# A change to a kernel

A Trainium2 kernel in raw Bass. Each change is traced through the code before it is run; then its result is given, and at the end why.

## The inputs

From the reference program:

~~~python
D_MODEL = 1024
BATCH = 1
SEQ = 256
DEPTH = 2
CHUNK = 64
Q_BLOCK = 128
PLE_DIM = 256
ROPE_THETA = 10000.0
EPS = 1e-6
MLA_HEADS = 8
MLA_NOPE_DIM = 64
MLA_ROPE_DIM = 32
MLA_QK_DIM = MLA_NOPE_DIM + MLA_ROPE_DIM
MLA_V_DIM = 64
MLA_Q_RANK = 256
MLA_KV_RANK = 128
DIFF_HEADS = 4
DIFF_HEAD_DIM = 64
DIFF_V_DIM = 2 * DIFF_HEAD_DIM
MIX_WIDTH = MLA_HEADS * MLA_V_DIM + DIFF_HEADS * DIFF_V_DIM
IN_SPLITS = (MLA_Q_RANK, MLA_KV_RANK, MLA_ROPE_DIM,
             DIFF_HEADS * 2 * DIFF_HEAD_DIM, DIFF_HEADS * 2 * DIFF_HEAD_DIM,
             DIFF_HEADS * DIFF_V_DIM)
IN_WIDTH = sum(IN_SPLITS)
N_GROUPS = 4
EXPERTS_PER_GROUP = 8
TOP_K_IN_GROUP = 2
EXPERT_FF = 256
kernel_name = "hymba_mla_diffattn_hier_moe_ple"
_drawn_inputs = setup_inputs
def setup_inputs(seed: int = 0) -> dict:
    key = jax.random.key(seed)
    ks = iter(jax.random.split(key, 40))
    f32 = jnp.float32
    def nrm(shape, scale):
        return jax.random.normal(next(ks), shape, f32) * scale
    def gain(shape):
        return 1.0 + 0.02 * jax.random.normal(next(ks), shape, f32)
    L, D = DEPTH, D_MODEL
    x = nrm((BATCH, SEQ, D), 1.0)
    p = nrm((DEPTH, BATCH, SEQ, PLE_DIM), 1.0)
    offset = jax.random.randint(next(ks), (BATCH, 1), 0, 64, dtype=jnp.int32) * CHUNK
    positions = (offset + jnp.arange(SEQ, dtype=jnp.int32)[None, :]).astype(jnp.int32)
    G, EP, F = N_GROUPS, EXPERTS_PER_GROUP, EXPERT_FF
    return {
        "x": x,
        "p": p,
        "positions": positions,
        "attn_norm": gain((L, D)),
        "w_in": nrm((L, D, IN_WIDTH), D ** -0.5),
        "q_a_norm": gain((L, MLA_Q_RANK)),
        "w_uq": nrm((L, MLA_Q_RANK, MLA_HEADS * MLA_QK_DIM), MLA_Q_RANK ** -0.5),
        "kv_a_norm": gain((L, MLA_KV_RANK)),
        "w_ukv": nrm((L, MLA_KV_RANK, MLA_HEADS * (MLA_NOPE_DIM + MLA_V_DIM)), MLA_KV_RANK ** -0.5),
        "mla_q_norm": gain((L, MLA_QK_DIM)),
        "mla_k_norm": gain((L, MLA_QK_DIM)),
        "diff_q_norm": gain((L, DIFF_HEAD_DIM)),
        "diff_k_norm": gain((L, DIFF_HEAD_DIM)),
        "lambda_q1": nrm((L, DIFF_HEAD_DIM), 0.1),
        "lambda_k1": nrm((L, DIFF_HEAD_DIM), 0.1),
        "lambda_q2": nrm((L, DIFF_HEAD_DIM), 0.1),
        "lambda_k2": nrm((L, DIFF_HEAD_DIM), 0.1),
        "diff_subln": gain((L, DIFF_V_DIM)),
        "w_out": nrm((L, MIX_WIDTH, D), MIX_WIDTH ** -0.5),
        "ffn_norm": gain((L, D)),
        "w_group": nrm((L, D, G), D ** -0.5),
        "b_group": nrm((L, G), 0.01),
        "w_router": nrm((L, D, G * EP), D ** -0.5),
        "b_router": nrm((L, G * EP), 0.01),
        "w_gate": nrm((L, G, EP, D, F), D ** -0.5),
        "w_up": nrm((L, G, EP, D, F), D ** -0.5),
        "w_down": nrm((L, G, EP, F, D), F ** -0.5),
        "ple_norm": gain((L, D)),
        "w_ple_gate": nrm((L, D, D), D ** -0.5),
        "w_ple_proj": nrm((L, PLE_DIM, D), PLE_DIM ** -0.5),
    }
def setup_inputs(seed=0):
    import zlib
    import numpy as np
    out = dict(_drawn_inputs(seed))
    spreads = {}
    factors = {'q_a_norm': 5.594,
     'kv_a_norm': 3.321,
     'mla_q_norm': 3.603,
     'mla_k_norm': 5.144,
     'b_group': 4.369,
     'b_router': 3.794,
     'ple_norm': 8.0}
    for name, (base, spread) in spreads.items():
        noise = np.random.default_rng([zlib.crc32(name.encode()), seed]).standard_normal(out[name].shape)
        drawn = base * np.exp(spread * noise) if base else spread * noise
        out[name] = __import__('jax').numpy.asarray(drawn.astype(out[name].dtype))
    for name, factor in factors.items():
        out[name] = (out[name] * factor).astype(out[name].dtype)
    return out
~~~

## The kernel

This version passes the check below. Parts that the changes do not touch are left out, as marked.

~~~python
import math
from contextlib import ExitStack
# ... lines 3 to 8 stand in the diff
AX = mybir.AxisListType
ds = bass.ds
P = 128
D = 1024
SEQ = 256
DEPTH = 2
TT = SEQ // P
KD = D // P
CHUNK = 64
EPS = 1e-6
PLE = 256
MH, NOPE, ROPE, MV = 8, 64, 32, 64
MQK = NOPE + ROPE
QR, KVR = 256, 128
DH, DHD = 4, 64
DV = 2 * DHD
MAPS = 2 * DH
SPLITS = [(0, 416), (416, 928), (928, 1440), (1440, 1952)]
NG, NEG, FF = 4, 8, 256
NE = NG * NEG
KF = FF // P
BLK = 64
# ... lines 31 to 39 stand in the diff
C_IOTA = C_MV + CHUNK
C_FM = C_IOTA + NSLOT
# ... lines 42 to 48 stand in the diff
TWO_PI_3 = 2.0 * math.pi - TWO_PI_1 - TWO_PI_2
ROUND = 12582912.0
PI = 3.1415925
def constants():
# ... lines 53 to 61 left out
    c[:, C_IOTA:C_IOTA + NSLOT] = np.arange(NSLOT)
    c[:, C_FM:C_FM + HB] = np.float32(10000.0) ** (-np.arange(0, ROPE, 2, dtype=np.float32) / ROPE)
# ... lines 64 to 72 stand in the diff
        kinds = [("z0", 2), ("z1", 2), ("z2", 2), ("z3", 2), ("uq", 1), ("ukv", 1), ("out0", 2), ("out1", 2)]
        kinds += [(("expert", e), 3) for e in range(NE)]
# ... lines 75 to 94 stand in the diff
T_BANK = (3, 4)
O_BANK = (1, 2)
DISP_BANK = (6, 7, 0, 1, 2, 3, 6, 7)
YT_BANK = (0, 1, 2, 3, 6, 7, 0, 1)
class Stage:
    def __init__(self, sem, n):
        self.sem, self.n = sem, n
    def at(self, layer, k=None):
        return self.sem, layer * self.n + (self.n if k is None else k)
def trunk_kernel(nc, x, p, positions, attn_norm, w_in, q_a_norm, w_uq, kv_a_norm, w_ukv, mla_q_norm,
# ... lines 105 to 107 left out
    with ExitStack() as ctx:
        def sb(name, shape, dt=F32):
            return ctx.enter_context(nc.sbuf_tensor(name, shape, dt))
        def sem(name):
            return ctx.enter_context(nc.semaphore(name))
        def stage(name, n):
            return Stage(sem(name), n)
        ctx.enter_context(nc.allow_non_contiguous_dma(reason="gains with one value per partition"))
        PS = ctx.enter_context(nc.psum_tensor("PS", [P, 8, CB], F32))
        ring = sb("ring", [P, RING * SLOT])
        cst = sb("cst", [P, NCONST])
# ... lines 119 to 131 left out
        g_diff = sb("g_diff", [P, DEPTH, 2, 2, DHD])
        bias = sb("bias", [P, DEPTH, NG + NE])
        w_rt = sb("w_rt", [P, DEPTH, KD, NG + NE])
# ... lines 135 to 141 stand in the diff
        trig_m = sb("trig_m", [P, 2, TT, 2, HB])
        trig_d = sb("trig_d", [P, 2, TT, 2, HD])
# ... lines 144 to 151 left out
        ods = sb("ods", [P, TT * DH])
        odr = sb("odr", [P, TT * DH])
# ... lines 154 to 160 stand in the diff
            v = area[:, used[0]:used[0] + n]
            used[0] += n
            assert used[0] <= AREA, used[0]
            return v
# ... lines 165 to 170 left out
        rtmp = part(1024)
# ... lines 172 to 186 left out
        ocat = sb("ocat", [P, TT, D])
        ocf = ocat[:, :, :].rearrange("p t n -> p (t n)")
# ... lines 189 to 203 left out
        used[0] = 0
        mTs = part(KD * (NSLOT + BLK)).rearrange("p (k s) -> p k s", k=KD)
        yTs = part(KD * (NSLOT + BLK)).rearrange("p (k s) -> p k s", k=KD)
# ... lines 207 to 231 stand in the diff
        one = {k: sem("one_" + k) for k in ("pow", "posf", "pTc0", "lamp", "lame", "ang", "sin", "trig", "gains")}
# ... lines 233 to 284 left out
        s_ctl = stage("ctl", 1)
# ... lines 286 to 288 left out
        s_Gc = stage("Gc", 1)
        s_disp = stage("disp", KD)
# ... lines 291 to 301 stand in the diff
        s_cmb = stage("cmb", 4)
        s_pp = stage("pp", 4)
        s_gt = stage("gt", 4)
        s_sg = stage("sg", 4)
        s_fin = stage("fin", 4)
        stored = sem("stored")
# ... lines 308 to 317 stand in the diff
            if idx < 4:
                a = 2 * (idx % 2)
# ... lines 320 to 338 stand in the diff
                    src = w_in[layer].rearrange("(p k) n -> p k n", k=KD)[:, :, a:b]
                    dst = slots(item, KD, b - a)
                elif kind == "uq":
                    src = w_uq[layer].rearrange("(p k) n -> p k n", k=2)
                    dst = slots(item, 2, MH * MQK)
                elif kind == "ukv":
                    src = w_ukv[layer]
                    dst = ring[:, s * SLOT:s * SLOT + 1024]
                elif kind[:3] == "out" or kind[:4] == "gate":
                    c = int(kind[-1])
                    w = w_out if kind[:3] == "out" else w_ple_gate
                    src = w[layer].rearrange("(p k) n -> p k n", k=KD)[:, :, c * CB:(c + 1) * CB]
                    dst = slots(item, KD, CB)
                else:
# ... lines 353 to 361 stand in the diff
                        dst = ring[:, s * SLOT:(s + 1) * SLOT]
                    else:
# ... lines 364 to 384 stand in the diff
                    sp.dma_start(out[0, t * P:(t + 1) * P, c * CB:(c + 1) * CB],
                                 h[:, t, c * CB:(c + 1) * CB]).then_inc(stored, 16)
            sp.wait_ge(stored, 16 * 2 * TT)
        @block.gpsimd
        def _(pool):
            chain = [0]
            s_chain = sem_pool
            def link(ins):
                chain[0] += 1
                ins.then_inc(s_chain, 1)
                pool.wait_ge(s_chain, chain[0])
            nc.gpsimd.memset(expo[:, :], -0.5).then_inc(one["pow"], 1)
            pool.wait_ge(one["pow"], 1)
            def root(dst, src, n, wait, done):
                pool.wait_ge(*wait)
                nc.gpsimd.tensor_tensor(dst, src, expo[:, 0:n], ALU.pow).then_inc(done.sem, 1)
            for l in range(DEPTH):
                root(rstd[:, :], mstat[:, :], TT, s_ms.at(l, 1), s_rs)
                pool.wait_ge(one["trig"], 6)
                pool.wait_ge(loaded["small"], 16 * N_SMALL)
# ... lines 405 to 443 left out
                pool.wait_ge(*s_hms.at(l, 5))
# ... lines 445 to 456 stand in the diff
                act.dma_start(dst, src).then_inc(loaded["small"], 16)
            for l in range(DEPTH):
# ... lines 459 to 481 left out
            def square_tiles(l, k):
                for t in range(TT):
                    if t == 0:
                        if k == 0 and l == 0:
                            act.wait_ge(loaded["x"], 32)
# ... lines 487 to 501 left out
            for l in range(DEPTH):
# ... lines 503 to 526 left out
                for t, b in enumerate((6, 0)):
# ... lines 528 to 532 left out
                    dst = qm[:, t, :].rearrange("p (b h n) -> p b h n", b=2, h=4)[:, :, :, 0:NOPE]
                    srcn = src.rearrange("p b (h n) -> p b h n", h=4)[:, :, :, 0:NOPE]
                    act.activation(dst, srcn, ACT.Copy).then_inc(s_qn.sem, 1)
                for t, b in enumerate((2, 4)):
# ... lines 537 to 540 left out
                    dst = junk.rearrange("p (t b h n) -> p t b h n", t=2, b=2, h=4)[:, t]
# ... lines 542 to 546 left out
                for j in range(6):
                    idx = 2 * j + 1
                    act.wait_ge(*s_hT.at(l, idx + 1))
                    rows, dst, gain = hT_dest(l, idx)
# ... lines 551 to 555 left out
                for m in range(16 + 1):
                    if m < 16:
# ... lines 558 to 560 left out
                        kind, hd = (0, m) if m < MAPS else (1, m - MAPS)
# ... lines 562 to 567 left out
                    if m >= 1 and (m - 1) % 2 == 1:
# ... lines 569 to 572 left out
                        act.activation(prT[:, 1, :], PS[:, 4, 0:384], ACT.Copy).then_inc(s_Ts.sem, 1)
# ... lines 574 to 585 left out
                for k in range(1, KD, 2):
                    act.wait_ge(*s_disp.at(l, k + 1))
# ... lines 588 to 600 stand in the diff
                square_tiles(l, 2)
# ... lines 602 to 607 left out
        def _(dve):
            chain = [0]
            def link(ins):
                chain[0] += 1
                ins.then_inc(sem_dve, 1)
# ... lines 613 to 624 stand in the diff
                    for cs in range(2):
                        ins = ts(ang[:, t, cs, :], freq, posf[:, t:t + 1], None, ALU.mult)
# ... lines 627 to 639 left out
                ts(red[:, :, :, :], red[:, :, :, :], PI, -PI, ALU.min, ALU.max).then_inc(one["ang"], 1)
            def rotary_tables():
                dve.wait_ge(one["sin"], 2)
                for dst, a, n in ((trig_m, 0, HB), (trig_d, HB, HD)):
                    cos, sin = trig_raw[:, :, 0, a:a + n], trig_raw[:, :, 1, a:a + n]
                    cp(dst[:, 0], cos.unsqueeze(2).broadcast_to([P, TT, 2, n])).then_inc(one["trig"], 1)
                    ts(dst[:, 1, :, 0, :], sin, -1.0, None, ALU.mult).then_inc(one["trig"], 1)
                    cp(dst[:, 1, :, 1, :], sin).then_inc(one["trig"], 1)
            def gains():
                dve.wait_ge(loaded["small"], 16 * N_SMALL)
                for l in range(DEPTH):
# ... lines 651 to 653 left out
                    for j in range(2):
                        link(tt(lamp[:, j, :], lamv[:, l, 2 * j, :], lamv[:, l, 2 * j + 1, :], ALU.mult))
                        red_(lams[:, l, j:j + 1], lamp[:, j, :], AX.X, ALU.add).then_inc(one["lamp"], 1)
                dve.wait_ge(one["lame"], 1)
# ... lines 658 to 661 left out
            def norm(l, k):
                dve.wait_ge(*s_sq_at(l, k))
                ts(mstat[:, :], ssh[:, :], 1.0 / D, EPS, ALU.mult, ALU.add).then_inc(s_ms.sem, 1)
                dve.wait_ge(*s_rs.at(l, k + 1))
                ts(hn[:, 1, :], h[:, 1, :], rstd[:, 1:2], None, ALU.mult).then_inc(s_hn1.sem, 1)
# ... lines 667 to 672 left out
            def head_ms(w, n):
                ts(ssq[:, w], ssq[:, w], 1.0 / n, EPS, ALU.mult, ALU.add).then_inc(s_hms.sem, 1)
# ... lines 675 to 684 left out
            for l in range(DEPTH):
                norm(l, 0)
# ... lines 687 to 695 stand in the diff
                ts(lms[:, TT:2 * TT], lss[:, TT:2 * TT], 1.0 / KVR, EPS, ALU.mult, ALU.add).then_inc(s_lms.sem, 1)
                link(cp(kr, bank(4, 2)[:, :, QR + KVR:QR + KVR + ROPE]))
                link(tt(krs[:, :, :], kr, kr, ALU.mult))
                red_(sskr[:, :], krs[:, :, :], AX.X, ALU.add).then_inc(s_kr.sem, 1)
# ... lines 700 to 717 left out
                ts(ckvT, PS[:, 5, 0:SEQ], g_ckv[:, l, 0:1], None, ALU.mult).then_inc(s_lTc.sem, 1)
# ... lines 719 to 732 left out
                for t, b in enumerate((6, 0)):
# ... lines 734 to 738 left out
                    dst = qm[:, t, :].rearrange("p (b h n) -> p b h n", b=2, h=4)[:, :, :, NOPE:MQK]
# ... lines 740 to 863 left out
                tt(R["dm"], R["m2"], R["m1"], ALU.subtract).then_inc(s_ra.sem, 1)
# ... lines 865 to 877 left out
                pos = PS[:, 5, 0:TT * NE].rearrange("p (t n) -> p t n", t=TT)
                for oh, t_, s in (("oh1", "t1", "s1"), ("oh2", "t2", "s2")):
                    link(tt(R[t_], R[oh], pos, ALU.mult))
                    link(red_(R[s], R[t_], AX.X, ALU.add))
                for t in range(TT):
                    link(ts(pdis[:, t, :], iota_slot, rt["s1"][:, t, :], None, ALU.is_equal))
# ... lines 884 to 897 stand in the diff
                    to = NE + 2 * NE * ((j + 1) % 2)
# ... lines 899 to 914 stand in the diff
                tt(GT, GT, gtmp, ALU.add).then_inc(s_GT.sem, 1)
# ... lines 916 to 931 stand in the diff
                for c in range(2):
# ... lines 933 to 948 left out
                dve.sem_inc(s_h.sem, 1)
        @block.tensor
        def _(pe):
            mm = nc.tensor.matmul
            def used():
                pe.drain().then_inc(weights_used, 1)
            def tr(dst, src, rows=P):
                return pe.transpose(dst, src, ident[0:rows, 0:rows] if rows < P else ident)
# ... lines 957 to 964 left out
            def aT_ready(l, n_):
# ... lines 966 to 977 stand in the diff
                transposed_pass(l, 0, hn)
                aT_ready(l, 0)
                for c, b in enumerate((4, 6, 0, 2)):
                    item = ITEM[l, f"z{c}"]
# ... lines 982 to 989 stand in the diff
                                     stop=(k == KD - 1))
# ... lines 991 to 1000 left out
                item = ITEM[l, "uq"]
# ... lines 1002 to 1012 left out
                item = ITEM[l, "ukv"]
# ... lines 1014 to 1101 left out
                for c in range(2):
                    item = ITEM[l, f"out{c}"]
# ... lines 1104 to 1129 left out
                mm(PS[:, 5, 3 * NE:4 * NE], ones, M1, start=False, stop=True).then_inc(s_pos.sem, 1)
                pe.wait_ge(*s_P.at(l))
                for k in range(KD):
                    if k >= 6:
                        pe.wait_ge(*(s_dv if k == 6 else s_da).at(l, 1))
# ... lines 1135 to 1140 stand in the diff
                for s in range(4):
                    for t in range(TT):
# ... lines 1143 to 1183 stand in the diff
                    s, half = j // 2, j % 2
                    for d in range(4):
                        ins = tr(PS[:, YT_BANK[j], d * P:(d + 1) * P], yTs[:, half * 4 + d, s * P:(s + 1) * P])
# ... lines 1187 to 1192 stand in the diff
                            ins = mm(bank(4 + 2 * c + t), G[:, s, t * P:(t + 1) * P], ys[:, s, c * CB:(c + 1) * CB],
                                     start=(s == 0), stop=(s == 3))
# ... lines 1195 to 1198 left out
                item = ITEM[l, "proj"]
                w = slots(item, 2, D)
                arrival(pe, item)
# ... lines 1202 to 1208 stand in the diff
                aT_ready(l, 3)
# ... lines 1210 to 1224 left out
def kernel(**inputs):
# ... lines 1226 to 1231 left out
    for name in _INS:
        a = _np.ascontiguousarray(inputs[name])
        arrays[f"in_{name}"] = a
        args.append(nc.dram_tensor(f"in_{name}", a.shape, _mybir.dt.from_np(a.dtype), kind="ExternalInput").ap())
    const = constants()
    arrays["in_const"] = const
    args.append(nc.dram_tensor("in_const", const.shape, _mybir.dt.float32, kind="ExternalInput").ap())
    args.append(nc.dram_tensor("out_0", (1, SEQ, D), _mybir.dt.float32, kind="ExternalOutput").ap())
# ... lines 1240 to 1242 left out
~~~

## The check

Each version is built for the chip and then run in the instruction-level simulator with its race detector on. The run must end, and the outputs must be finite and agree with the reference within bounds. A version can fail by a data race, a semaphore race, a deadlock, NaN or inf, wrong values, a read of memory that it has not written, or a refusal by the build. The simulator fills memory that was never written with NaN and refuses most reads of bytes that still belong to an earlier tile.

## Change 1, to the kernel above

~~~diff
--- before.py
+++ after.py
@@ -3,6 +3,7 @@
 import concourse.bass as bass
 from concourse import mybir
 F32 = mybir.dt.float32
+F32R = mybir.dt.float32r
 I32 = mybir.dt.int32
 ALU = mybir.AluOpType
 ACT = mybir.ActivationFunctionType
@@ -31,9 +32,14 @@
 NSLOT = 2 * SEQ
 CB = 512
 SLOT = 2048
-EPI = 4
-RING = 3 * EPI
-EXPERT_ITERS = NE // EPI
+REGIONS = 3
+RING = 3 * REGIONS
+CHUNKS = 6
+CH = 3 * SLOT // CHUNKS
+NBUF = 3
+POOL_CHUNKS = (2, 5)
+DVE_CHUNKS = tuple(c for c in range(CHUNKS) if c not in POOL_CHUNKS)
+MAXBLK = NE + NSLOT // BLK
 HB = ROPE // 2
 HD = DHD // 2
 C_ID, C_TRI, C_ONE, C_MU, C_MV = 0, 128, 256, 384, 512
@@ -42,7 +48,10 @@
 C_FD = C_FM + HB
 C_E32 = C_FD + HD
 C_G4 = C_E32 + NE
-NCONST = C_G4 + NG
+C_MOD = C_G4 + NG
+C_J = C_MOD + NE
+C_II = C_J + 1
+NCONST = C_II + P
 INV_2PI = 1.0 / (2.0 * math.pi)
 TWO_PI_1 = 6.28125
 TWO_PI_2 = 2029 / 2.0 ** 20
@@ -64,9 +73,12 @@
     c[:, C_FD:C_FD + HD] = np.float32(10000.0) ** (-np.arange(0, DHD, 2, dtype=np.float32) / DHD)
     c[:, C_E32:C_E32 + NE] = np.arange(NE)
     c[:, C_G4:C_G4 + NG] = np.arange(NG)
+    c[:, C_MOD:C_MOD + NE] = np.arange(NE) % REGIONS
+    c[:, C_J] = np.arange(P)
+    c[:, C_II:C_II + P] = np.tile(np.eye(BLK), (2, 2))
     return c
 def stream_plan():
-    items, pos, used = [], 0, 0
+    items, pos, used = {}, 0, 0
     owner = [0] * RING
     fills = [0] * RING
     for layer in range(DEPTH):
@@ -75,20 +87,23 @@
         kinds += [("proj", 1), ("gate0", 2), ("gate1", 2)]
         for kind, n in kinds:
             expert = isinstance(kind, tuple)
+            if kind == ("expert", 0):
+                pos += -pos % RING
             if not expert and pos % RING + n > RING:
                 pos += RING - pos % RING
             slots = [(pos + j) % RING for j in range(n)]
-            need = max(owner[s] for s in slots)
-            used += 1
+            dense = max([owner[s] for s in slots if not isinstance(owner[s], tuple)], default=0)
+            after = max([owner[s][1] for s in slots if isinstance(owner[s], tuple)], default=None)
+            if not expert:
+                used += 1
             for j, s in enumerate(slots):
-                owner[s] = used
-                if expert or j == 0:
+                owner[s] = kind if expert else used
+                if not expert and j == 0:
                     fills[s] += 1
-            items.append((layer, kind, slots, need, [fills[s] for s in slots], used))
+            items[layer, kind] = (slots, dense, after, [fills[s] for s in slots])
             pos += n
     return items
-ITEMS = stream_plan()
-ITEM = {(i[0], i[1]): i for i in ITEMS}
+ITEM = stream_plan()
 N_SMALL = DEPTH * (3 + DH + 4 + 12 + 4 + 4)
 HT_BANK = (6, 7, 0, 1, 2, 3, 4, 5, 6, 7, 0, 1)
 S_BANK = (5, 6, 7, 0)
@@ -135,7 +150,6 @@
         lams = sb("lams", [P, DEPTH, 2])
         lame = sb("lame", [P, DEPTH, 2])
         neglam = sb("neglam", [P, DEPTH])
-        pT = sb("pT", [P, DEPTH, 2, SEQ])
         posi = sb("posi", [P, TT], I32)
         posf = sb("posf", [P, TT])
         NF = HB + HD
@@ -154,7 +168,7 @@
         mstat = sb("mstat", [P, TT])
         rstd = sb("rstd", [P, TT])
         expo = sb("expo", [P, 32])
-        AREA = 12288
+        AREA = 11904
         area = sb("area", [P, AREA])
         used = [0]
         def part(n, **dims):
@@ -207,25 +221,38 @@
         ys = area[:, 0:4 * D].rearrange("p (s d) -> p s d", s=4)
         pdis = part(TT * NSLOT).rearrange("p (t s) -> p t s", t=TT)
         GT = part(TT * NSLOT).rearrange("p (t s) -> p t s", t=TT)
-        G = part(4 * SEQ).rearrange("p (s t) -> p s t", s=4)
+        G = pdis.rearrange("p t s -> p (t s)").rearrange("p (s t) -> p s t", s=4)
+        GTf = GT.rearrange("p t s -> p (t s)")
+        pin = GTf[:, 0:TT * PLE].rearrange("p (t n) -> p t n", t=TT)
+        pT = GTf[:, TT * PLE:2 * TT * PLE].rearrange("p (k t) -> p k t", k=2)
         gtmp = ocat[:, :, 0:NSLOT]
-        sg = ocat[:, 0, 0:KF * BLK]
-        hb = ocat[:, 1, 0:KF * BLK]
+        gur = ocf[:, 0:CB]
+        yraw = ocf[:, CB:CB + D]
+        sg = ocf[:, CB + D:CB + D + KF * BLK].rearrange("p (k s) -> p k s", k=KF)
+        hb = ocf[:, CB + D + KF * BLK:CB + D + 2 * KF * BLK].rearrange("p (k s) -> p k s", k=KF)
+        w_hi = sb("w_hi", [P, NBUF, CH], F32R)
+        w_lo = sb("w_lo", [P, NBUF, CH], F32R)
+        x_hl = sb("x_hl", [P, KD, 2 * BLK], F32R)
+        h_hl = sb("h_hl", [P, KF, 2 * BLK], F32R)
+        raw = ring[:, :].rearrange("p (r s n) -> p r s n", r=REGIONS, s=3)
         rt = {}
         for name, shape in dict(lg=NG + NE, gmax=1, geq=NG, gc=NG, gi=1, goh=NG, gd=NG, ge=NG, gs=1, gw=1, pen=NG,
                                 ml=NE, m1=1, eq=NE, c1=NE, i1=1, oh1=NE, ml2=NE, m2=1, c2=NE, i2=1, oh2=NE,
                                 dm=1, e2=1, w2=1, w1=1, den=1, M=NE, Mpre=NE, s1=1, s2=1, t1=NE, t2=NE).items():
             rt[name] = sb("rt_" + name, [P, TT, shape])
         Mp = sb("Mp", [P, NE])
-        cnt = sb("cnt", [1, 6, NE])
-        pfx = sb("pfx", [1, 8, NE])
+        cnt = sb("cnt", [P, 4, NE])
+        pfx = sb("pfx", [P, 4, NE])
+        boh = sb("boh", [P, 4, NE])
+        blk4 = sb("blk4", [P, 4])
         carry = sb("carry", [1, 1])
-        ctlf = sb("ctlf", [1, NE, 4])
-        ctl = sb("ctl", [1, NE * 4], I32)
+        ctl = sb("ctl", [4, 1 + P], I32)
+        ctle = sb("ctle", [1, NE + 2], I32)
+        ctlef = sb("ctlef", [1, NE + 2])
         sig = area[:, 4 * D:4 * D + 4 * CB].rearrange("p (j n) -> p j n", j=4)
         prod = area[:, 6 * D:6 * D + 4 * CB].rearrange("p (j n) -> p j n", j=4)
-        pin = rtmp.rearrange("p (l t n) -> p l t n", l=DEPTH, t=TT)
         arrived = [sem(f"arrived{s}") for s in range(RING)]
+        expert_arrived = [sem(f"expert_arrived{r}") for r in range(REGIONS)]
         weights_used = sem("weights_used")
         loaded = {k: sem("loaded_" + k) for k in ("x", "const", "p", "small")}
         sem_pool, sem_dve = sem("pool_order"), sem("dve_order")
@@ -291,11 +318,29 @@
         s_dv = stage("dv", KD // 2)
         s_da = stage("da", KD // 2)
         s_pad = stage("pad", 1)
-        s_gu = sem("gu")
+        s_Gl = stage("Gl", 1)
+        s_pTt = stage("pTt", 1)
+        s_pTc = stage("pTc", 1)
+        s_blkT = stage("blkT", 1)
+        s_blk = stage("blk", 1)
+        s_used = stage("moe_used", 1)
+        expert_ready = sem("expert_ready")
+        region_free = sem("region_free")
+        s_xh = sem("x_hi")
+        s_xl = sem("x_lo")
+        s_hi = sem("w_hi_ready")
+        s_lod = sem("w_lo_dve")
+        s_lop = sem("w_lo_pool")
+        s_ch = sem("chunk_used")
+        s_gue = sem("gu_copied")
+        s_B = sem("gu_turned")
         s_silu = sem("silu")
-        s_hid = sem("hid")
-        s_y = sem("y")
-        s_yc = sem("yc")
+        s_hs = sem("h_steps")
+        s_hl = sem("h_ready")
+        s_C = sem("down")
+        s_ye = sem("y_copied")
+        s_D = sem("y_turned")
+        s_yc = sem("y_placed")
         s_yT = stage("yT", 8)
         s_yv = stage("yv", 4)
         s_ya = stage("ya", 4)
@@ -308,10 +353,10 @@
         def bank(b, n=1):
             return PS[:, b, :] if n == 1 else PS[:, b:b + n, :]
         def slots(item, k, n):
-            s = item[2][0]
+            s = item[0][0]
             return ring[:, s * SLOT:s * SLOT + k * n].rearrange("p (k n) -> p k n", k=k)
         def arrival(eng, item):
-            eng.wait_ge(arrived[item[2][0]], 16 * item[4][0])
+            eng.wait_ge(arrived[item[0][0]], 16 * item[3][0])
         def s_sq_at(l, k):
             return s_sq.at(l, TT * (k + 1))
         def hT_dest(l, idx):
@@ -320,19 +365,33 @@
                 return P, (qTd if idx < 2 else kTd)[:, a:a + 2, :], None
             a = 2 * ((idx - 4) % 4)
             return MQK, (qTm if idx < 8 else kTm)[0:MQK, a:a + 2, :], None if idx < 8 else g_k[:, l:l + 1]
-        def column(first, b):
-            return nc.s_assert_within(first + b * BLK, 0, NSLOT, skip_runtime_bounds_check_because=
-                                      "a block starts at or before the last of the expert's slots")
+        def block_column(eng, j):
+            return eng.value_load(ctl[0:1, ds(j, 1)], min_val=0, max_val=NSLOT)
+        def block_counts(eng):
+            blocks = eng.value_load(ctle[0:1, NE:NE + 1], min_val=NE, max_val=MAXBLK)
+            before = eng.value_load(ctle[0:1, NE + 1:NE + 2], min_val=0, max_val=DEPTH * MAXBLK)
+            return blocks, before
+        def raw_chunk(region, c):
+            if c < 4:
+                return raw[:, ds(region, 1), 0:2, c * 512:(c + 1) * 512].rearrange("p o s n -> p (o s) n")
+            return raw[:, ds(region, 1), 2:3, (c - 4) * CH:(c - 3) * CH].rearrange("p o s n -> p (o s) n")
+        def part_chunk(t, c):
+            v = t[:, c % NBUF, :]
+            return v.rearrange("p (s n) -> p s n", s=2 if c < 4 else 1)
         block = ctx.enter_context(nc.Block())
         @block.sync
         def _(sp):
             for t in range(TT):
                 sp.dma_start(h[:, t, :], x[0, t * P:(t + 1) * P, :]).then_inc(loaded["x"], 16)
             sp.dma_start(cst[:, :], const).then_inc(loaded["const"], 16)
-            def load(item):
-                layer, kind, slot, need, _, _ = item
-                if need:
-                    sp.wait_ge(weights_used, need)
+            def load(layer, kind):
+                item = ITEM[layer, kind]
+                slot, dense, after, _ = item
+                if dense:
+                    sp.wait_ge(weights_used, dense)
+                if after is not None:
+                    sp.wait_ge(s_C, sp.value_load(ctle[0:1, after:after + 1], min_val=1, max_val=999) + 1)
+                    sp.sem_inc(region_free, 1)
                 s = slot[0]
                 if kind[0] == "z":
                     a, b = SPLITS[int(kind[1])]
@@ -353,9 +412,9 @@
                     src = w_ple_proj[layer].rearrange("(p k) n -> p k n", k=2)
                     dst = slots(item, 2, D)
                 sp.dma_start(dst, src).then_inc(arrived[s], 16)
-            def load_expert(layer, e, slot):
+            def load_expert(layer, e, region):
                 for part_, w in enumerate((w_gate, w_up, w_down)):
-                    s = slot[part_]
+                    s = 3 * region + part_
                     if part_ < 2:
                         src = w[layer].rearrange("g e (p k) f -> (g e) p (k f)", k=KD)[ds(e, 1)]
                         src = src.rearrange("o p n -> (o p) n")
@@ -364,21 +423,39 @@
                         src = w[layer].rearrange("g e (k p) d -> (g e) p k d", p=P)[ds(e, 1)]
                         src = src.rearrange("o p k d -> (o p) k d")
                         dst = ring[:, s * SLOT:(s + 1) * SLOT].rearrange("p (k d) -> p k d", k=KF)
-                    sp.dma_start(dst, src).then_inc(arrived[s], 16)
+                    sp.dma_start(dst, src).then_inc(expert_arrived[region], 16)
+            def ready(layer, region, turn):
+                fills = layer * len(range(region, NE, REGIONS)) + 1
+                sp.wait_ge(expert_arrived[region], (turn + fills) * (3 * 16))
+                sp.sem_inc(expert_ready, 1)
+            def next_expert(layer, e, region, turn):
+                over = sp.value_load(ctle[0:1, ds(e - REGIONS, 1)], min_val=1, max_val=999)
+                sp.wait_ge(s_C, over + 1)
+                sp.sem_inc(region_free, 1)
+                load_expert(layer, e, region)
+                before = (region - 1) % REGIONS
+                ready(layer, before, turn - (1 if region == 0 else 0))
             for layer in range(DEPTH):
                 for kind in ("z0", "z1", "z2", "z3", "uq", "ukv", "out0", "out1"):
-                    load(ITEM[layer, kind])
-                first = [ITEM[layer, ("expert", e)] for e in range(EPI)]
-                for e, item in enumerate(first):
-                    if item[3]:
-                        sp.wait_ge(weights_used, item[3])
-                    load_expert(layer, e, item[2])
-                with sp.Fori(1, EXPERT_ITERS) as i:
-                    for u, item in enumerate(first):
-                        sp.wait_ge(weights_used, i * EPI + (item[5] - EPI))
-                        load_expert(layer, i * EPI + u, item[2])
+                    load(layer, kind)
+                for e in range(REGIONS):
+                    dense = ITEM[layer, ("expert", e)][1]
+                    if dense:
+                        sp.wait_ge(weights_used, dense)
+                    load_expert(layer, e, e)
+                for e in range(REGIONS - 1):
+                    ready(layer, e, 0)
+                sp.wait_ge(*s_ctl.at(layer))
+                with sp.Fori(1, NE // REGIONS) as i:
+                    for r in range(REGIONS):
+                        next_expert(layer, i * REGIONS + r, r, i)
+                for e in range(NE // REGIONS * REGIONS, NE):
+                    next_expert(layer, e, e % REGIONS, e // REGIONS)
+                ready(layer, (NE - 1) % REGIONS, (NE - 1) // REGIONS)
+                sp.wait_ge(*s_Gc.at(layer))
+                sp.dma_start(pin, p[layer, 0].rearrange("(t p) n -> p t n", p=P)).then_inc(s_Gl.sem, 16)
                 for kind in ("proj", "gate0", "gate1"):
-                    load(ITEM[layer, kind])
+                    load(layer, kind)
             for t in range(TT):
                 for c in range(2):
                     sp.wait_ge(*s_fin.at(DEPTH - 1, 2 * t + c + 1))
@@ -445,12 +522,18 @@
                 nc.gpsimd.tensor_tensor(odr[:, :], ods[:, :], expo[:, 0:TT * DH], ALU.pow).then_inc(s_hrs.sem, 1)
                 root(rstd[:, :], mstat[:, :], TT, s_ms.at(l, 2), s_rs)
                 nc.gpsimd.memset(mTs[:, :, NSLOT:NSLOT + BLK], 0.0).then_inc(s_pad.sem, 1)
+                pool.wait_ge(*s_ctl.at(l))
+                blocks, before = block_counts(pool)
+                with pool.Fori(0, blocks) as j:
+                    region = pool.value_load(ctl[1:2, ds(j + 1, 1)], min_val=0, max_val=REGIONS - 1)
+                    for n, c in enumerate(POOL_CHUNKS):
+                        pool.wait_ge(s_hi, (before + j) * CHUNKS + (c + 1))
+                        nc.gpsimd.tensor_tensor(part_chunk(w_lo, c), raw_chunk(region, c),
+                                                part_chunk(w_hi, c).bitcast(F32), ALU.subtract).then_inc(s_lop, 1)
                 root(rstd[:, :], mstat[:, :], TT, s_ms.at(l, 3), s_rs)
         @block.scalar
         def _(act):
             act.dma_start(posi[:, :], positions.rearrange("b (t p) -> p (b t)", p=P)).then_inc(loaded["p"], 16)
-            for l in range(DEPTH):
-                act.dma_start(pin[:, l], p[l, 0].rearrange("(t p) n -> p t n", p=P)).then_inc(loaded["p"], 16)
             n = [0]
             def small_load(dst, src):
                 n[0] += 1
@@ -588,13 +671,25 @@
                     act.activation(mTs[:, k, 0:NSLOT], PS[:, DISP_BANK[k], :], ACT.Copy,
                                    scale=g_in[:, l, 2, k:k + 1]).then_inc(s_da.sem, 1)
                 act.wait_ge(*s_ctl.at(l))
-                with act.Fori(0, NE) as e:
-                    nb = act.value_load(ctl[0:1, ds(e * 4 + 1, 1)], min_val=1, max_val=4)
-                    base = act.value_load(ctl[0:1, ds(e * 4 + 2, 1)], min_val=0, max_val=96)
-                    with act.Fori(0, nb) as b:
-                        act.wait_ge(s_gu, base + b + 1)
-                        act.wait_ge(s_hid, base + b)
-                        act.activation(sg, PS[:, 4, 0:KF * BLK], ACT.Silu).then_inc(s_silu, 1)
+                act.wait_ge(*s_dv.at(l))
+                act.wait_ge(*s_da.at(l))
+                act.wait_ge(*s_pad.at(l))
+                blocks, before = block_counts(act)
+                with act.Fori(0, blocks) as j:
+                    first = block_column(act, j + 1)
+                    region = act.value_load(ctl[1:2, ds(j + 1, 1)], min_val=0, max_val=REGIONS - 1)
+                    expert = act.value_load(ctl[2:3, ds(j + 1, 1)], min_val=1, max_val=NE)
+                    act.wait_ge(s_ch, (before + j) * CHUNKS + 1)
+                    act.activation(x_hl[:, :, 0:BLK], mTs[:, :, ds(first, BLK)], ACT.Copy).then_inc(s_xh, 1)
+                    act.wait_ge(expert_ready, expert + l * NE)
+                    for c in range(CHUNKS):
+                        act.wait_ge(s_ch, (before + j) * CHUNKS + (c + 1))
+                        act.activation(part_chunk(w_hi, c), raw_chunk(region, c), ACT.Copy).then_inc(s_hi, 1)
+                    act.wait_ge(s_ch, (before + j) * CHUNKS + (4 + NBUF))
+                    act.activation(gur, PS[:, 4, :], ACT.Copy).then_inc(s_gue, 1)
+                    act.wait_ge(s_B, before + j + 1)
+                    act.activation(sg, PS[:, 5, :].rearrange("p (q s) -> p q s", q=4)[:, 0:KF, 0:BLK],
+                                   ACT.Silu).then_inc(s_silu, 1)
                 for j in range(4):
                     act.wait_ge(*s_yT.at(l, 2 * j + 2))
                     act.activation(ys[:, j, CB:2 * CB], PS[:, YT_BANK[2 * j + 1], :], ACT.Copy).then_inc(s_ya.sem, 1)
@@ -613,12 +708,16 @@
                 dve.wait_ge(sem_dve, chain[0])
             tt, ts, stt = nc.vector.tensor_tensor, nc.vector.tensor_scalar, nc.vector.scalar_tensor_tensor
             cp, red_ = nc.vector.tensor_copy, nc.vector.tensor_reduce
+            dve.sem_inc(s_ch, NBUF)
+            dve.sem_inc(s_C, 1)
+            dve.sem_inc(s_D, 1)
+            dve.sem_inc(s_yc, 1)
             nc.vector.memset(g_in[0:64, :, 1, :], 1.0)
             nc.vector.memset(g_k[:, :], 1.0)
             link(nc.vector.memset(carry[:, :], 0.0))
             def rotary_angles():
                 dve.wait_ge(loaded["const"], 16)
-                dve.wait_ge(loaded["p"], 16 * (1 + DEPTH))
+                dve.wait_ge(loaded["p"], 16)
                 link(cp(posf[:, :], posi[:, :]))
                 freq = cst[:, C_FM:C_FM + NF]
                 for t in range(TT):
@@ -687,9 +786,7 @@
                 if l == 0:
                     rotary_tables()
                     gains()
-                    dve.wait_ge(one["pTc0"], 1)
-                    cp(pT[:, :, :, :].rearrange("p l k t -> p (l k t)"),
-                       bank(6, 2).rearrange("p b n -> p (b n)")).then_inc(one["gains"], 1)
+                    dve.sem_inc(one["gains"], 1)
                 evac_pass(l, 0)
                 dve.wait_ge(*s_lsq.at(l))
                 ts(lms[:, 0:TT], lss[:, 0:TT], 1.0 / QR, EPS, ALU.mult, ALU.add)
@@ -884,14 +981,13 @@
                     ins = stt(out=pdis[:, t, :], in0=iota_slot, scalar=rt["s2"][:, t, :], in1=pdis[:, t, :],
                               op0=ALU.is_equal, op1=ALU.add)
                 ins.then_inc(s_P.sem, 1)
-                off = PS[0:1, 5, 2 * NE:3 * NE]
-                link(cp(cnt[:, 0, :], PS[0:1, 5, 3 * NE:4 * NE]))
-                link(ts(cnt[:, 1, :], cnt[:, 0, :], BLK + 0.5, 1.0, ALU.is_gt, ALU.add))
-                link(stt(out=cnt[:, 2, :], in0=cnt[:, 0, :], scalar=2 * BLK + 0.5, in1=cnt[:, 1, :], op0=ALU.is_gt, op1=ALU.add))
-                link(stt(out=cnt[:, 3, :], in0=cnt[:, 0, :], scalar=3 * BLK + 0.5, in1=cnt[:, 2, :], op0=ALU.is_gt, op1=ALU.add))
-                blocks = cnt[:, 3, :]
+                off, cnts = PS[:, 5, 2 * NE:3 * NE], PS[:, 5, 3 * NE:4 * NE]
+                link(ts(cnt[:, 0, :], cnts, BLK + 0.5, 1.0, ALU.is_gt, ALU.add))
+                link(stt(out=cnt[:, 1, :], in0=cnts, scalar=2 * BLK + 0.5, in1=cnt[:, 0, :], op0=ALU.is_gt, op1=ALU.add))
+                link(stt(out=cnt[:, 2, :], in0=cnts, scalar=3 * BLK + 0.5, in1=cnt[:, 1, :], op0=ALU.is_gt, op1=ALU.add))
+                per = cnt[:, 2, :]
                 link(nc.vector.memset(pfx[:, :, :], 0.0))
-                link(cp(pfx[:, 1, :], blocks))
+                link(cp(pfx[:, 1, :], per))
                 flat = pfx[:, :, :].rearrange("p a n -> p (a n)")
                 at = NE
                 for j in range(5):
@@ -899,16 +995,30 @@
                     link(tt(flat[:, to:to + NE], flat[:, at:at + NE], flat[:, at - 2 ** j:at + NE - 2 ** j], ALU.add))
                     at = to
                 run = flat[:, at:at + NE]
-                cp(ctlf[:, :, 0], off)
-                cp(ctlf[:, :, 1], blocks)
-                nc.vector.memset(ctlf[:, :, 3], 0.0)
-                link(stt(out=ctlf[:, :, 2], in0=run, scalar=carry[:, 0:1], in1=blocks, op0=ALU.add, op1=ALU.subtract))
-                link(ts(carry[:, :], flat[:, at + NE - 1:at + NE], carry[:, 0:1], None, ALU.add))
-                cp(ctl[:, :], ctlf[:, :, :].rearrange("p e c -> p (e c)")).then_inc(s_ctl.sem, 1)
+                jcol = cst[:, C_J:C_J + 1]
+                link(ts(boh[:, 0, :], run, jcol, None, ALU.is_le))
+                link(red_(blk4[:, 3:4], boh[:, 0, :], AX.X, ALU.add))
+                link(ts(boh[:, 1, :], cst[:, C_E32:C_E32 + NE], blk4[:, 3:4], None, ALU.is_equal))
+                link(tt(boh[:, 2, :], run, per, ALU.subtract))
+                link(stt(out=boh[:, 2, :], in0=boh[:, 2, :], scalar=-float(BLK), in1=off, op0=ALU.mult, op1=ALU.add))
+                link(tt(boh[:, 2, :], boh[:, 2, :], boh[:, 1, :], ALU.mult))
+                link(red_(blk4[:, 0:1], boh[:, 2, :], AX.X, ALU.add))
+                link(stt(out=blk4[:, 0:1], in0=jcol, scalar=float(BLK), in1=blk4[:, 0:1], op0=ALU.mult, op1=ALU.add))
+                link(tt(boh[:, 3, :], boh[:, 1, :], cst[:, C_MOD:C_MOD + NE], ALU.mult))
+                link(red_(blk4[:, 1:2], boh[:, 3, :], AX.X, ALU.add))
+                ts(blk4[:, 2:3], blk4[:, 3:4], 1.0, None, ALU.add).then_inc(s_blk.sem, 1)
+                link(ts(ctlef[:, 0:NE], run[0:1], carry[:, 0:1], None, ALU.add))
+                cp(ctlef[:, NE:NE + 1], run[0:1, NE - 1:NE])
+                link(cp(ctlef[:, NE + 1:NE + 2], carry[:, :]))
+                link(ts(carry[:, :], run[0:1, NE - 1:NE], carry[:, 0:1], None, ALU.add))
+                cp(ctle[:, :], ctlef[:, :])
+                nc.vector.memset(ctl[:, 0:1], 0)
                 for k in range(0, KD, 2):
                     dve.wait_ge(*s_disp.at(l, k + 1))
                     ts(mTs[:, k, 0:NSLOT], PS[:, DISP_BANK[k], :], g_in[:, l, 2, k:k + 1], None,
                        ALU.mult).then_inc(s_dv.sem, 1)
+                dve.wait_ge(*s_blkT.at(l))
+                cp(ctl[:, 1:1 + P], PS[0:4, 5, 4 * NE:4 * NE + P]).then_inc(s_ctl.sem, 1)
                 for t in range(TT):
                     ts(GT[:, t, :], iota_slot, rt["s1"][:, t, :], rt["w1"][:, t, :], ALU.is_equal, ALU.mult)
                     link(ts(gtmp[:, t, :], iota_slot, rt["s2"][:, t, :], rt["w2"][:, t, :], ALU.is_equal, ALU.mult))
@@ -916,16 +1026,45 @@
                 dve.wait_ge(*s_GTt.at(l))
                 cp(G.rearrange("p s t -> p (s t)"), bank(0, 2).rearrange("p b n -> p (b n)")).then_inc(s_Gc.sem, 1)
                 dve.wait_ge(*s_ctl.at(l))
-                with dve.Fori(0, NE) as e:
-                    first = dve.value_load(ctl[0:1, ds(e * 4, 1)], min_val=0, max_val=NSLOT)
-                    nb = dve.value_load(ctl[0:1, ds(e * 4 + 1, 1)], min_val=1, max_val=4)
-                    base = dve.value_load(ctl[0:1, ds(e * 4 + 2, 1)], min_val=0, max_val=96)
-                    with dve.Fori(0, nb) as b:
-                        dve.wait_ge(s_silu, base + b + 1)
-                        tt(hb, sg, PS[:, 4, KF * BLK:2 * KF * BLK], ALU.mult).then_inc(s_hid, 1)
-                        dve.wait_ge(s_y, base + b + 1)
-                        cp(yTs[:, :, ds(column(first, b), BLK)],
-                           PS[:, 5, :].rearrange("p (k s) -> p k s", k=KD)).then_inc(s_yc, 1)
+                dve.wait_ge(*s_da.at(l))
+                blocks, before = block_counts(dve)
+                def copy_y(at):
+                    dve.wait_ge(s_C, at + 1)
+                    dve.wait_ge(s_D, at + (l + 1))
+                    cp(yraw, bank(6, 2).rearrange("p b n -> p (b n)")).then_inc(s_ye, 1)
+                def place_y(at, j):
+                    col = block_column(dve, j)
+                    dve.wait_ge(s_D, at + (l + 2))
+                    cp(yTs[:, :, ds(col, BLK)],
+                       bank(0, 2).rearrange("p b (k s) -> p (b k) s", s=2 * BLK)[:, :, 0:BLK]).then_inc(s_yc, 1)
+                def low_part(at, region, c):
+                    dve.wait_ge(s_hi, at * CHUNKS + (c + 1))
+                    tt(part_chunk(w_lo, c), raw_chunk(region, c), part_chunk(w_hi, c).bitcast(F32),
+                       ALU.subtract).then_inc(s_lod, 1)
+                with dve.Fori(0, blocks) as j:
+                    at = before + j
+                    first = block_column(dve, j + 1)
+                    region = dve.value_load(ctl[1:2, ds(j + 1, 1)], min_val=0, max_val=REGIONS - 1)
+                    dve.wait_ge(s_xh, at + 1)
+                    tt(x_hl[:, :, BLK:2 * BLK], mTs[:, :, ds(first, BLK)], x_hl[:, :, 0:BLK].bitcast(F32),
+                       ALU.subtract).then_inc(s_xl, 1)
+                    for c in DVE_CHUNKS[0:2]:
+                        low_part(at, region, c)
+                    copy_y(at)
+                    for c in DVE_CHUNKS[2:]:
+                        low_part(at, region, c)
+                    dve.wait_ge(s_silu, at + 1)
+                    tt(hb, sg, PS[:, 5, :].rearrange("p (q s) -> p q s", q=4)[:, KF:2 * KF, 0:BLK],
+                       ALU.mult).then_inc(s_hs, 1)
+                    dve.wait_ge(s_hs, at * 2 + 1)
+                    cp(h_hl[:, :, 0:BLK], hb).then_inc(s_hs, 1)
+                    dve.wait_ge(s_hs, at * 2 + 2)
+                    tt(h_hl[:, :, BLK:2 * BLK], hb, h_hl[:, :, 0:BLK].bitcast(F32), ALU.subtract).then_inc(s_hl, 1)
+                    place_y(at, j)
+                copy_y(before + blocks)
+                place_y(before + blocks, blocks)
+                dve.wait_ge(*s_pTt.at(l))
+                cp(pT.rearrange("p k t -> p (k t)"), PS[:, 5, :]).then_inc(s_pTc.sem, 1)
                 for j in range(4):
                     dve.wait_ge(*s_yT.at(l, 2 * j + 1))
                     cp(ys[:, j, 0:CB], PS[:, YT_BANK[2 * j], :]).then_inc(s_yv.sem, 1)
@@ -966,12 +1105,6 @@
                 pe.wait_ge(*s_aTv.at(l, 2 * n_ + 2))
                 pe.wait_ge(*s_aTs.at(l, 2 * n_ + 2))
             pe.wait_ge(loaded["const"], 16)
-            pe.wait_ge(loaded["p"], 16 * (1 + DEPTH))
-            for l in range(DEPTH):
-                for k in range(2):
-                    for t in range(TT):
-                        ins = tr(PS[:, 6 + l, k * SEQ + t * P:k * SEQ + (t + 1) * P], pin[:, l, t, k::2])
-            ins.then_inc(one["pTc0"], 1)
             for l in range(DEPTH):
                 pe.wait_ge(*s_hn0.at(l, 1))
                 pe.wait_ge(*s_hn1.at(l, 1))
@@ -982,8 +1115,6 @@
                     n = SPLITS[c][1] - SPLITS[c][0]
                     w = slots(item, KD, n)
                     arrival(pe, item)
-                    if c == 1 and l == 0:
-                        pe.wait_ge(one["gains"], 1)
                     for t in range(TT):
                         for k in range(KD):
                             ins = mm(PS[:, b + t, 0:n], aT[:, k, t * P:(t + 1) * P], w[:, k, :], start=(k == 0),
@@ -1135,6 +1266,8 @@
                     for t in range(TT):
                         ins = mm(bank(DISP_BANK[k]), hn[:, t, k::KD], pdis[:, t, :], start=(t == 0), stop=(t == TT - 1))
                     ins.then_inc(s_disp.sem, 1)
+                pe.wait_ge(*s_blk.at(l))
+                tr(PS[0:4, 5, 4 * NE:4 * NE + P], blk4[:, :]).then_inc(s_blkT.sem, 1)
                 pe.wait_ge(*s_GT.at(l))
                 pe.wait_ge(*s_dv.at(l))
                 pe.wait_ge(*s_da.at(l))
@@ -1143,41 +1276,55 @@
                         c = (s % 2) * SEQ + t * P
                         ins = tr(PS[:, s // 2, c:c + P], GT[:, t, s * P:(s + 1) * P])
                 ins.then_inc(s_GTt.sem, 1)
-                pe.wait_ge(*s_pad.at(l))
                 pe.wait_ge(*s_ctl.at(l))
-                first = [ITEM[l, ("expert", e)] for e in range(EPI)]
-                with pe.Fori(0, EXPERT_ITERS) as i:
-                    for u, item in enumerate(first):
-                        s0, s1, s2 = item[2]
-                        wg = ring[:, s0 * SLOT:(s0 + 1) * SLOT].rearrange("p (k f) -> p k f", k=KD)
-                        wu = ring[:, s1 * SLOT:(s1 + 1) * SLOT].rearrange("p (k f) -> p k f", k=KD)
-                        wd = ring[:, s2 * SLOT:(s2 + 1) * SLOT].rearrange("p (k d) -> p k d", k=KF)
-                        at = (i * EPI + u) * 4
-                        off = pe.value_load(ctl[0:1, ds(at, 1)], min_val=0, max_val=NSLOT)
-                        nb = pe.value_load(ctl[0:1, ds(at + 1, 1)], min_val=1, max_val=4)
-                        base = pe.value_load(ctl[0:1, ds(at + 2, 1)], min_val=0, max_val=96)
-                        with pe.Fori(0, nb) as b:
-                            for part_ in range(2):
-                                pe.wait_ge(arrived[item[2][part_]], i * 16 + 16 * item[4][part_])
-                            for q in range(2 * KF):
-                                w = (wg, wu)[q // KF]
-                                for k in range(KD):
-                                    ins = mm(PS[:, 4, q * BLK:(q + 1) * BLK], w[:, k, (q % KF) * P:(q % KF + 1) * P],
-                                             mTs[:, k, ds(column(off, b), BLK)], start=(k == 0), stop=(k == KD - 1))
-                            ins.then_inc(s_gu, 1)
-                            pe.wait_ge(s_hid, base + b + 1)
-                            pe.wait_ge(s_yc, base + b)
-                            pe.wait_ge(arrived[item[2][2]], i * 16 + 16 * item[4][2])
-                            for d in range(KD):
-                                for k in range(KF):
-                                    ins = mm(PS[:, 5, d * BLK:(d + 1) * BLK], wd[:, k, d * P:(d + 1) * P],
-                                             hb[:, k * BLK:(k + 1) * BLK], start=(k == 0), stop=(k == KF - 1))
-                            ins.then_inc(s_y, 1)
-                        used()
                 pe.wait_ge(*s_Gc.at(l))
-                last = pe.value_load(ctl[0:1, 4 * NE - 2:4 * NE - 1], min_val=0, max_val=96)
-                nlast = pe.value_load(ctl[0:1, 4 * NE - 3:4 * NE - 2], min_val=1, max_val=4)
-                pe.wait_ge(s_yc, last + nlast)
+                blocks, before = block_counts(pe)
+                def chunk(at, c):
+                    if c in POOL_CHUNKS:
+                        pe.wait_ge(s_lop, at * len(POOL_CHUNKS) + (POOL_CHUNKS.index(c) + 1))
+                    else:
+                        pe.wait_ge(s_lod, at * len(DVE_CHUNKS) + (DVE_CHUNKS.index(c) + 1))
+                    for n in range(2):
+                        for half, w in enumerate((w_hi, w_lo)):
+                            if c < 4:
+                                v = w[:, c % NBUF, :].rearrange("p (s k f) -> p s k f", s=2, k=2)[:, :, n, :]
+                                ins = mm(PS[:, 4, :], x_hl[:, 2 * c + n, :], v, start=(c == 0 and n == 0 and half == 0),
+                                         stop=(c == 3 and n == 1 and half == 1))
+                            else:
+                                v = w[:, c % NBUF, n * CB:(n + 1) * CB]
+                                ins = mm(PS[:, 6 + n, :], h_hl[:, c - 4, :], v, start=(c == 4 and half == 0),
+                                         stop=(c == 5 and half == 1))
+                    ins.then_inc(s_ch, 1)
+                    return ins
+                pair = cst[:, C_II:C_II + P]
+                def turn_y(at):
+                    pe.wait_ge(s_ye, at + (l + 1))
+                    pe.wait_ge(s_yc, at + (l + 1))
+                    for d in range(KD):
+                        ins = mm(PS[:, d // 4, d % 4 * P:(d % 4 + 1) * P], yraw[:, d * P:(d + 1) * P], pair,
+                                 start=True, stop=True)
+                    ins.then_inc(s_D, 1)
+                with pe.Fori(0, blocks) as j:
+                    at = before + j
+                    pe.wait_ge(s_xl, at + 1)
+                    for c in range(4):
+                        chunk(at, c)
+                    pe.wait_ge(s_gue, at + 1)
+                    for q in range(2 * KF):
+                        ins = mm(PS[:, 5, q * P:(q + 1) * P], gur[:, q * P:(q + 1) * P], pair, start=True, stop=True)
+                    ins.then_inc(s_B, 1)
+                    turn_y(at)
+                    pe.wait_ge(s_hl, at + 1)
+                    for c in range(4, 6):
+                        ins = chunk(at, c)
+                    pe.drain().then_inc(s_C, 1)
+                turn_y(before + blocks)
+                pe.wait_ge(s_Gl.sem, 16 * (l + 1))
+                for k in range(2):
+                    for t in range(TT):
+                        ins = tr(PS[:, 5, k * SEQ + t * P:k * SEQ + (t + 1) * P], pin[:, t, k::2])
+                ins.then_inc(s_pTt.sem, 1)
+                pe.wait_ge(s_yc, before + blocks + (l + 2))
                 for j in range(8):
                     if j >= 6:
                         pe.wait_ge(*(s_yv if j == 6 else s_ya).at(l, 1))
@@ -1187,6 +1334,7 @@
                     ins.then_inc(s_yT.sem, 1)
                 pe.wait_ge(*s_yv.at(l))
                 pe.wait_ge(*s_ya.at(l))
+                pe.wait_ge(*s_pTc.at(l))
                 for c in range(2):
                     for t in range(TT):
                         for s in range(4):
@@ -1202,7 +1350,7 @@
                 for t in range(TT):
                     for c in range(2):
                         for k in range(2):
-                            ins = mm(bank(4 + 2 * t + c), pT[:, l, k, t * P:(t + 1) * P], w[:, k, c * CB:(c + 1) * CB],
+                            ins = mm(bank(4 + 2 * t + c), pT[:, k, t * P:(t + 1) * P], w[:, k, c * CB:(c + 1) * CB],
                                      start=(k == 0), stop=(k == 1))
                         ins.then_inc(s_pp.sem, 1)
                 used()
~~~

### Trace

1. Hunks in order.
- Constants: `RING` 12 to 9 slots, `CHUNKS=6`, `CH=1024`, `NBUF=3`; `C_MOD`, `C_J`, `C_II` added.
- `stream_plan`: items become a dict, experts leave `weights_used` and `fills`.
- Buffers: `pT` tile removed, `AREA` 11904, `G` over `pdis`, `pin`/`pT` over `GT`, new `w_hi`, `w_lo`, `x_hl`, `h_hl` (F32R), `gur`, `yraw`, `sg`, `hb` in `ocat`, `ctl` [4,129], `ctle` [1,34].
- Many new semaphores; SP loads experts by region.
- Pool, ACT, DVE and PE each run one loop over `blocks`. `pin` is loaded per layer. The start-up transposes and the `gains` wait on PE go.

2. Space. Ring falls 24576 B, `pT` 4096, area 1536, `cnt` 256, `pfx` 512, `ctlf` 512: −31488. Added: `w_hi`+`w_lo` 24576, `x_hl` 4096, `h_hl` 1024, cst 644, `boh` 512, `blk4` 16, `ctl` 4, `ctle`+`ctlef` 272: 31144. Net −344 B before rounding. MoE parts: 4608+4608+1024+1024=11264, under 11904. The attention parts are partly left out.

3. Ring plan. Layer 0: z0 to z3 take 0–7, uq 8, ukv 0, out0 1–2, out1 3–4; pos 14 rounds to 18. Experts end at 114, with e29 in 6–8, e30 in 0–2, e31 in 3–5. proj takes 6 (after 29), gate0 7–8 (29), gate1 0–1 (30). Layer 1: z0 2–3 (after 31), z1 4–5 (31), z2 6–7 dense, z3 0–1, uq 2, ukv 3, out0 4–5, out1 6–7, experts from 135, a multiple of 9. Eleven dense items match the remaining `used()` calls, since the expert one is removed too.

4. Does SP wait for the right expert? `ctle[e]` is the inclusive block prefix plus carry, and `s_C` starts at 1, so `wait_ge(s_C, over + 1)` means all blocks through e are finished. Every expert has at least one block. `next_expert(3)` waits for e0, loads region 0, then readies region 2 at turn 0, which is e2. A middle trip, e=16 (i=5, region 1), readies region 0 turn 5, e15. Trips 30 and 31 ready 29 and 30, and the last `ready(layer, 1, 10)` is e31. Counts are (turn+fills)·48 with no later DMA outstanding in that region, so the full count is genuine. ACT needs `expert + l*NE`: e3 becomes ready once e1 has finished, before its first block is due. No cycle.

5. Block table. `pfx` has 4 rows; the scan goes NE→3NE→NE→3NE→NE→3NE, and reads below each land in zero rows. `blk4[:,3]` counts `run <= j`, giving the expert; column = off − 64(run−per) + 64j; region is e%3; row 2 is e+1. Transposed to [4,128] in bank 5 columns 128–255 after `s_blk`, which follows DVE's last read of `off` and `cnts`. At most 40 blocks, inside 128.
Are rows other than 0 of `off` valid? The counts use `ones` on all partitions; the line writing `off` is left out, so this remains unseen.
`ctl[:, 0:1]` is cleared before the `s_ctl` copy on the same in-order DVE stream.

6. Chunk ring. `s_ch` starts at 3. ACT's chunk c waits 6at+c+1, so 6at+c−2 chunks are consumed: exactly the former user of buffer c%3 is gone (6%3=0). `x_hl` waits 6at+1, meaning chunk 3 of the previous block is complete; `gur` waits 6at+7, chunk 3 of this block. The low writers wait on `s_hi`, which carries the same guarantee for `w_lo`. PE waits `s_lod` 4at+1..4 and `s_lop` 2at+1..2, matching DVE chunks (0,1,3,4) and Pool chunks (2,5).

7. Could the first trip hang? at=0: ACT x_hi, hi 0–2; DVE x_lo, low 0,1, `copy_y(0)` with `s_C`≥1 and `s_D`≥1, both preset. PE chunk 0 frees hi 3, then low 3; chunk 1 frees hi 4, chunk 2 frees hi 5. Chunk 3, gue, B, `turn_y(0)` with `s_ye`=1 and `s_yc`=1, silu, hs, hl, chunks 4 and 5, C=2. DVE place: `s_D`≥2 met. Middle trip at=10: D≥11 for copy, `s_yc`≥11 for the turn, D≥12 for place, all consistent. The tail gives ye=B+1, D=B+2, yc=B+2. Layer 1 starts at=B0 wanting ye B0+2, yc B0+2, D≥B0+2: they agree. It closes.

8. The two-engine semaphores: DVE presets `s_ch`, `s_C`, `s_D` at start-up, and PE's first increments depend on much later DVE work. No wait can be met by a different order.

9. Banks. Bank 4: PE rewrites in the next block after waiting `s_gue`. Bank 5: after `s_hl`, which follows both the silu and DVE reads. Banks 6/7: PE's chunk 4 follows `s_ye` in `turn_y`. Banks 0/1: `turn_y` waits `s_yc`; the first follows `s_Gc`. The stale bank 6/7 copied at at=0 is dispatch data, finite, since DVE waits `s_da`; its placement at column 0 is overwritten by block 0 at the next place.

10. Maths. Stationary [x_hi|x_lo] against w_hi and w_lo gives rows s and s+64; `pair` sums them while turning. Chunk c holds k=2c,2c+1 for gate and up, matching `x_hl[:, 2*c+n]`; bank 4 gets gate 0–255, up 256–511. Down chunks hold k=c−4, 1024 columns into banks 6,7. `yTs` k equals bank·4+quarter. The moving operand is [P,2,256] and the output [P,512]: equal counts. That fits one bank. Start flags occur once per bank per group.

11. Aliases. `G` over `pdis`: the dispatch matmuls precede `s_GTt`. `pin` DMA waits `s_Gc`, after PE has read `GT`. `pT` is beyond `pin` in `GTf`; PE waits `s_Gl` 16(l+1) and `s_pTc`. `ys` covers `mTs` only after all blocks. `sg`, `hb` end at 2048, the width of `ocf`. `h_hl` is rewritten only after `copy_y` has waited for PE's previous drain.
`ctle` in layer 1 is rewritten after weights that SP loads following its last read.

12. `dve.sem_inc(one["gains"], 1)` replaces an increment tied to a copy. The Trainium skill's PSUM page says sequencer-only increments are not completion signals. Would a consumer see unfinished gains? The printed PE waiter is removed, and it guarded only PSUM 6/7. Any other waiter, and the end of `gains()`, are left out. No failure can be shown there.

13. Operands: Pool touches only SBUF; ACT, DVE and Pool write `w_hi`, `w_lo`, `x_hl`, `h_hl` as F32R, so both matmul operands share a dtype. Bitcasts to F32 keep size.

14. Weighed: no fault is established. The riskiest access is the reuse of `w_hi`/`w_lo` three chunks later, closed by `act.wait_ge(s_ch, (before + j) * CHUNKS + (c + 1))`. Residual doubt is the `gains` increment, the unseen `off` rows and builder limits. The forecast is a pass.

Verdict before the run: it passes the check (chance of passing: 77 in 100).

### Result

The version passed the check.

## Why change 1 passed

A near version failed with a data race:

~~~text
RaceCondition: Single-core race (core 0)
READ(area) without proper synchronization with prior op WRITE(area) which is Activation instruction #150, but this READ is only synchronized with Activation instructions through #149.
Prior Instruction I-1001 : ACT Activation wait:S[disp]>=4 out=[dt.float32@area_set+1728:[[11904, 128], [1, 512]]] in=[dt.float32@PS_set+512:[[4096, 128], [1, 512]], 0, dt.float32@g_in_set+19:[[64, 128], [1, 1]], 0] func=ActivationFunctionType.Copy  update:S[da]++1
[cut]
~~~

From that version to this one:

~~~diff
--- before.py
+++ after.py
@@ -673,4 +673,5 @@
                 act.wait_ge(*s_ctl.at(l))
                 act.wait_ge(*s_dv.at(l))
+                act.wait_ge(*s_da.at(l))
                 act.wait_ge(*s_pad.at(l))
                 blocks, before = block_counts(act)
~~~

The easiest break is ACT reading its own output. It writes the odd-k tiles of `mTs` with `.then_inc(s_da.sem, 1)`. Its loop then reads all eight in `act.activation(x_hl[:, :, 0:BLK], mTs[:, :, ds(first, BLK)], ACT.Copy)`. In the kernel before the change the printed reader of `mTs` was PE, after its own `s_da` wait. Moving a read onto ACT adds a same-engine read after write, and `act.wait_ge(*s_da.at(l))` closes it.

The near version lacks only that line. Its message names a write at `area_set+1728`, which is 3 × 576, so k=3, agreeing with `wait:S[disp]>=4`. The read was ordered only through #149, likely the k=1 copy: PE waits for the first `s_da` increment before its k=7 dispatch, and ACT waits for that dispatch. The reader's line is cut; likely it is the first `x_hl` copy.

The deciding rule comes from the message: between two Activation instructions, queue order does not count as completion. The VectorE skill page supports it, saying a same-engine read after write needs a semaphore and that a ScalarE accumulator output used as the next op's `scale` was read stale. This exact ACT pair was not run on a chip. DVE's `mTs` read is covered by its own `s_da` wait and by `dve.wait_ge(s_xh, at + 1)`.

The trace in hindsight. The forecast was right. Steps 4, 6, 7 and 9 carried it, closing the region, chunk-ring and bank handshakes. The ACT read of ACT-written `mTs` was never examined. Step 9 names `s_da` only for DVE and bank 6/7 data, and step 14 picked `w_hi`/`w_lo` reuse as the riskiest access.

Step 11 is false in "`sg`, `hb` end at 2048": CB + D + 2·KF·BLK is 512 + 1024 + 256 = 1792, inside the 2048 of `ocf`. The other sums recount, among them 31488, 31144, 11264 and slot position 135.

Steps 5 and 12 rested on left-out lines, the `off` rows and other `gains` waiters. The pass settles both, and the builder limits, for this check only.

To carry over. When a change moves a read of a buffer onto an engine that also writes part of it, check that this engine's own last write is covered too, by a wait for its full count, by a wait that follows from it through another engine, or by an explicit drain, not only the other engines' writes.
